# Handover from the backward retention phase to attention: more staging homes for the prepared Q/K/V pairs, and earlier staging of head 0's keys and queries

A Trainium2 kernel in raw Bass, reviewed for correctness before it was run.

## The reference

~~~python
import jax, jax.numpy as jnp
from jax import lax
import numpy as np
D_MODEL = 1024
BATCH = 1
SEQ = 2048
DEPTH = 1
DEC_BATCH = 1
DEC_SEQ = 512
PAST_LEN = 128
MIX_WIDTH = D_MODEL
RET_WIDTH = MIX_WIDTH // 2
RET_HEADS = 4
RET_DK = RET_WIDTH // RET_HEADS
RET_DV = RET_WIDTH // RET_HEADS
RET_CHUNK = 128
MLA_HEADS = 8
MLA_D_NOPE = 64
MLA_D_ROPE = 32
MLA_D_V = (MIX_WIDTH - RET_WIDTH) // MLA_HEADS
MLA_Q_LORA = D_MODEL // 4
MLA_KV_LORA = D_MODEL // 8
MLA_BLOCK_Q = 128
N_EXPERTS = 16
EXPERT_FF = D_MODEL
EC_CAPACITY_FACTOR = 2
ROPE_BASE = 10000.0
LN_EPS = 1e-5
RMS_EPS = 1e-6
DN_ALPHA = (2.0 * DEPTH) ** 0.25
DN_BETA = (8.0 * DEPTH) ** -0.25
IN_COLS = 4 * RET_WIDTH + MLA_Q_LORA + MLA_KV_LORA + MLA_D_ROPE
kernel_name = "hymba_retnet_mla_ec_moe_encoder"
def layer_norm(x, w, b):
    xf = x.astype(jnp.float32)
    mu = jnp.mean(xf, axis=-1, keepdims=True)
    var = jnp.mean(jnp.square(xf - mu), axis=-1, keepdims=True)
    return ((xf - mu) * lax.rsqrt(var + LN_EPS) * w.astype(jnp.float32) + b.astype(jnp.float32)).astype(x.dtype)
def rms_norm(x, w):
    xf = x.astype(jnp.float32)
    ms = jnp.mean(jnp.square(xf), axis=-1, keepdims=True)
    return (xf * lax.rsqrt(ms + RMS_EPS) * w.astype(jnp.float32)).astype(x.dtype)
def rope(x):
    S, d = x.shape[1], x.shape[-1]
    inv = 1.0 / (ROPE_BASE ** (jnp.arange(0, d, 2, dtype=jnp.float32) / d))
    ang = jnp.arange(S, dtype=jnp.float32)[:, None] * inv[None, :]
    shape = (S,) + (1,) * (x.ndim - 3) + (d // 2,)
    cos = jnp.cos(ang).reshape(shape)
    sin = jnp.sin(ang).reshape(shape)
    xf = x.astype(jnp.float32)
    x1, x2 = xf[..., : d // 2], xf[..., d // 2:]
    return jnp.concatenate([x1 * cos - x2 * sin, x2 * cos + x1 * sin], axis=-1).astype(x.dtype)
def retention_one_direction(q, k, v, log_gamma, strict):
    B, H, S, dk = q.shape
    dv = v.shape[-1]
    C = RET_CHUNK
    n = S // C
    qc = q.reshape(B, H, n, C, dk)
    kc = k.reshape(B, H, n, C, dk)
    vc = v.reshape(B, H, n, C, dv)
    pos = jnp.arange(C, dtype=jnp.float32)
    diff = pos[:, None] - pos[None, :]
    mask = (diff > 0) if strict else (diff >= 0)
    decay = jnp.where(mask[None], jnp.exp(log_gamma[:, None, None] * jnp.maximum(diff, 0.0)[None]), 0.0)
    scores = jnp.einsum('bhncd,bhnmd->bhncm', qc, kc) * decay[None, :, None]
    o_intra = jnp.einsum('bhncm,bhnme->bhnce', scores, vc)
    k_w = jnp.exp(log_gamma[:, None] * (C - 1 - pos)[None, :])
    kv = jnp.einsum('bhncd,bhnce->nbhde', kc * k_w[None, :, None, :, None], vc)
    chunk_decay = jnp.exp(log_gamma * C)[None, :, None, None]
    def step(state, kv_c):
        return chunk_decay * state + kv_c, state
    _, prev = lax.scan(step, jnp.zeros((B, H, dk, dv), q.dtype), kv)
    q_w = jnp.exp(log_gamma[:, None] * (pos + 1.0)[None, :])
    o_cross = jnp.einsum('bhncd,nbhde->bhnce', qc * q_w[None, :, None, :, None], prev)
    return (o_intra + o_cross).reshape(B, H, S, dv)
def bidirectional_retention(q, k, v, log_gamma_fwd, log_gamma_bwd):
    fwd = retention_one_direction(q, k, v, log_gamma_fwd, False)
    flip = lambda t: jnp.flip(t, axis=2)
    bwd = flip(retention_one_direction(flip(q), flip(k), flip(v), log_gamma_bwd, True))
    return fwd + bwd
def mla_attention(q_nope, q_rope, k_nope, k_rope, v):
    B, S, H, _ = q_nope.shape
    nb = S // MLA_BLOCK_Q
    scale = (MLA_D_NOPE + MLA_D_ROPE) ** -0.5
    def to_blocks(t):
        return jnp.moveaxis(t.reshape((B, nb, MLA_BLOCK_Q) + t.shape[2:]), 1, 0)
    def block(args):
        qn, qr = args
        s = (jnp.einsum('bqhd,bkhd->bhqk', qn, k_nope)
             + jnp.einsum('bqhd,bkd->bhqk', qr, k_rope)).astype(jnp.float32) * scale
        p = jax.nn.softmax(s, axis=-1).astype(v.dtype)
        return jnp.einsum('bhqk,bkhd->bqhd', p, v)
    out = lax.map(block, (to_blocks(q_nope), to_blocks(q_rope)))
    return jnp.moveaxis(out, 0, 1).reshape(B, S, H * MLA_D_V)
def token_mixer(x, w_in, ret_decay_fwd, ret_decay_bwd, ret_gn_w, mla_q_norm_w, mla_w_uq,
                mla_kv_norm_w, mla_w_ukv, mla_out_norm_w, w_out):
    B, S, _ = x.shape
    proj = x @ w_in
    sizes = [RET_WIDTH, RET_WIDTH, RET_WIDTH, RET_WIDTH, MLA_Q_LORA, MLA_KV_LORA, MLA_D_ROPE]
    offsets = np.cumsum(sizes)[:-1].tolist()
    rq, rk, rv, rg, cq, ckv, kr = jnp.split(proj, offsets, axis=-1)
    rq = rope(rq.reshape(B, S, RET_HEADS, RET_DK))
    rk = rope(rk.reshape(B, S, RET_HEADS, RET_DK)) * (RET_DK ** -0.5)
    rv = rv.reshape(B, S, RET_HEADS, RET_DV)
    to_bhsd = lambda t: jnp.transpose(t, (0, 2, 1, 3)).astype(jnp.float32)
    o = bidirectional_retention(to_bhsd(rq), to_bhsd(rk), to_bhsd(rv),
                                jax.nn.log_sigmoid(ret_decay_fwd.astype(jnp.float32)),
                                jax.nn.log_sigmoid(ret_decay_bwd.astype(jnp.float32)))
    o = jnp.transpose(o, (0, 2, 1, 3))
    mu = jnp.mean(o, axis=-1, keepdims=True)
    var = jnp.mean(jnp.square(o - mu), axis=-1, keepdims=True)
    o = ((o - mu) * lax.rsqrt(var + LN_EPS)).reshape(B, S, RET_WIDTH) * ret_gn_w.astype(jnp.float32)
    ret_out = jax.nn.silu(rg) * o.astype(x.dtype)
    q = (rms_norm(cq, mla_q_norm_w) @ mla_w_uq).reshape(B, S, MLA_HEADS, MLA_D_NOPE + MLA_D_ROPE)
    q_nope, q_rope = q[..., :MLA_D_NOPE], rope(q[..., MLA_D_NOPE:])
    kv = (rms_norm(ckv, mla_kv_norm_w) @ mla_w_ukv).reshape(B, S, MLA_HEADS, MLA_D_NOPE + MLA_D_V)
    k_nope, v = kv[..., :MLA_D_NOPE], kv[..., MLA_D_NOPE:]
    k_rope = rope(kr)
    mla_out = rms_norm(mla_attention(q_nope, q_rope, k_nope, k_rope, v), mla_out_norm_w)
    return jnp.concatenate([ret_out, mla_out], axis=-1) @ w_out
def expert_choice_moe(x2d, w_router, w_gate, w_up, w_down):
    n, D = x2d.shape
    cap = EC_CAPACITY_FACTOR * n // N_EXPERTS
    affinity = jax.nn.softmax((x2d @ w_router).astype(jnp.float32), axis=-1)
    gates, idx = lax.top_k(affinity.T, cap)
    xe = x2d[idx]
    h = jax.nn.silu(jnp.einsum('ecd,edf->ecf', xe, w_gate)) * jnp.einsum('ecd,edf->ecf', xe, w_up)
    ye = jnp.einsum('ecf,efd->ecd', h, w_down) * gates[..., None].astype(x2d.dtype)
    return jnp.zeros_like(x2d).at[idx.reshape(-1)].add(ye.reshape(-1, D))
def encoder_layer(x, w_in, ret_decay_fwd, ret_decay_bwd, ret_gn_w, mla_q_norm_w, mla_w_uq,
                  mla_kv_norm_w, mla_w_ukv, mla_out_norm_w, w_out, ln1_w, ln1_b,
                  w_router, w_gate, w_up, w_down, ln2_w, ln2_b):
    mix = token_mixer(x, w_in, ret_decay_fwd, ret_decay_bwd, ret_gn_w, mla_q_norm_w, mla_w_uq,
                      mla_kv_norm_w, mla_w_ukv, mla_out_norm_w, w_out)
    x = layer_norm(DN_ALPHA * x + mix, ln1_w, ln1_b)
    B, S, D = x.shape
    moe = expert_choice_moe(x.reshape(B * S, D), w_router, w_gate, w_up, w_down).reshape(B, S, D)
    return layer_norm(DN_ALPHA * x + moe, ln2_w, ln2_b)
def setup_inputs(seed: int = 0) -> dict:
    key = jax.random.key(seed)
    ks = jax.random.split(key, 24)
    f32 = jnp.float32
    nrm = lambda k, shape, scale: jax.random.normal(k, shape, f32) * scale
    decay_base = jnp.asarray(np.log(2.0 ** (5 + np.arange(RET_HEADS)) - 1.0), f32)
    return {
        "x_prompt": nrm(ks[0], (BATCH, SEQ, D_MODEL), 1.0),
        "x_sample": nrm(ks[1], (DEC_BATCH, DEC_SEQ, D_MODEL), 1.0),
        "w_in": nrm(ks[2], (DEPTH, D_MODEL, IN_COLS), D_MODEL ** -0.5),
        "ret_decay_fwd": decay_base[None] + nrm(ks[3], (DEPTH, RET_HEADS), 0.1),
        "ret_decay_bwd": decay_base[None] + nrm(ks[4], (DEPTH, RET_HEADS), 0.1),
        "ret_gn_w": 1.0 + nrm(ks[5], (DEPTH, RET_WIDTH), 0.01),
        "mla_q_norm_w": 1.0 + nrm(ks[6], (DEPTH, MLA_Q_LORA), 0.01),
        "mla_w_uq": nrm(ks[7], (DEPTH, MLA_Q_LORA, MLA_HEADS * (MLA_D_NOPE + MLA_D_ROPE)), MLA_Q_LORA ** -0.5),
        "mla_kv_norm_w": 1.0 + nrm(ks[8], (DEPTH, MLA_KV_LORA), 0.01),
        "mla_w_ukv": nrm(ks[9], (DEPTH, MLA_KV_LORA, MLA_HEADS * (MLA_D_NOPE + MLA_D_V)), MLA_KV_LORA ** -0.5),
        "mla_out_norm_w": 1.0 + nrm(ks[10], (DEPTH, MLA_HEADS * MLA_D_V), 0.01),
        "w_out": nrm(ks[11], (DEPTH, MIX_WIDTH, D_MODEL), MIX_WIDTH ** -0.5 * DN_BETA),
        "ln1_w": 1.0 + nrm(ks[12], (DEPTH, D_MODEL), 0.01),
        "ln1_b": nrm(ks[13], (DEPTH, D_MODEL), 0.01),
        "w_router": nrm(ks[14], (DEPTH, D_MODEL, N_EXPERTS), D_MODEL ** -0.5),
        "w_gate": nrm(ks[15], (DEPTH, N_EXPERTS, D_MODEL, EXPERT_FF), D_MODEL ** -0.5),
        "w_up": nrm(ks[16], (DEPTH, N_EXPERTS, D_MODEL, EXPERT_FF), D_MODEL ** -0.5),
        "w_down": nrm(ks[17], (DEPTH, N_EXPERTS, EXPERT_FF, D_MODEL), EXPERT_FF ** -0.5 * DN_BETA),
        "ln2_w": 1.0 + nrm(ks[18], (DEPTH, D_MODEL), 0.01),
        "ln2_b": nrm(ks[19], (DEPTH, D_MODEL), 0.01),
    }
def reference(x_prompt, x_sample, w_in, ret_decay_fwd, ret_decay_bwd, ret_gn_w, mla_q_norm_w, mla_w_uq,
              mla_kv_norm_w, mla_w_ukv, mla_out_norm_w, w_out, ln1_w, ln1_b, w_router, w_gate, w_up,
              w_down, ln2_w, ln2_b):
    y_prompt = x_prompt
    y_sample = x_sample
    for l in range(DEPTH):
        layer_params = (w_in[l], ret_decay_fwd[l], ret_decay_bwd[l], ret_gn_w[l], mla_q_norm_w[l], mla_w_uq[l],
                        mla_kv_norm_w[l], mla_w_ukv[l], mla_out_norm_w[l], w_out[l], ln1_w[l], ln1_b[l],
                        w_router[l], w_gate[l], w_up[l], w_down[l], ln2_w[l], ln2_b[l])
        y_prompt = encoder_layer(y_prompt, *layer_params)
        y_sample = encoder_layer(y_sample, *layer_params)
    return (y_prompt, y_sample)
_drawn_inputs = setup_inputs
def setup_inputs(seed=0):
    import zlib
    import numpy as np
    out = dict(_drawn_inputs(seed))
    spreads = {}
    factors = {'ret_gn_w': 8.0,
     'mla_q_norm_w': 8.0,
     'mla_kv_norm_w': 7.296,
     'mla_out_norm_w': 8.0,
     'ln1_w': 4.835,
     'ln1_b': 5.082,
     'ln2_w': 5.783,
     'ln2_b': 5.681}
    for name, (base, spread) in spreads.items():
        noise = np.random.default_rng([zlib.crc32(name.encode()), seed]).standard_normal(out[name].shape)
        drawn = base * np.exp(spread * noise) if base else spread * noise
        out[name] = __import__('jax').numpy.asarray(drawn.astype(out[name].dtype))
    for name, factor in factors.items():
        out[name] = (out[name] * factor).astype(out[name].dtype)
    return out
~~~

## The kernel before

This version passed the check below.

Parts that the change does not touch are left out, as marked.

~~~python
from contextlib import ExitStack
import concourse.bass as bass
from concourse import mybir
F32 = mybir.dt.float32
F32R = mybir.dt.float32r
BF16 = mybir.dt.bfloat16
F16 = mybir.dt.float16
I32 = mybir.dt.int32
ALU = mybir.AluOpType
ACT = mybir.ActivationFunctionType
AX = mybir.AxisListType.X
P = 128
D = 1024
DK = D // P
SEQ_P, SEQ_S = 2048, 512
T = SEQ_P + SEQ_S
NT = T // P
NTP = SEQ_P // P
RH, RD = 4, 128
RW = RH * RD
QL, KVL, KR = 256, 128, 32
LAT = QL + KVL + KR
MH, MN, MV = 8, 64, 64
E, FF = 16, 1024
CAP_P, CAP_S = 2 * SEQ_P // E, 2 * SEQ_S // E
ALPHA = 2.0 ** 0.25
LN_EPS, RMS_EPS = 1e-5, 1e-6
RSCALE = float(RD) ** -0.5
MSCALE = float(MN + KR) ** -0.5
C_ID, C_TRI, C_D1, C_D2 = 0, 128, 256, 384
C_POS = 512
C_KEEP = C_POS + 4
C_IOTA = C_KEEP + 2 * NT
C_TOK = C_IOTA + CAP_P
C_W = C_TOK + 2 * NT
def wait_from_one(eng, sem, n):
    if isinstance(n, int) and n <= 0:
        return
    eng.wait_ge(sem, n)
def wait_apart(eng, sem, n, passed):
    eng.wait_ge(sem, n).then_inc(passed, 1)
def mm3(pe, out, a, b, first, last):
    pe.matmul(out, a[0], b[0], start=first, stop=False)
    pe.matmul(out, a[0], b[1], start=False, stop=False)
# ... lines 45 to 53 left out
class Core:
# ... lines 55 to 58 left out
    def sem(self, name):
        self.counted.append(self.nc.alloc_semaphore(name))
        return self.counted[-1]
    def lasting_sem(self, name):
        self.lasting.append(self.nc.alloc_semaphore(name))
# ... lines 64 to 71 left out
def setup_phase(c, ctx):
    nc = c.nc
    gap = lambda n, width: ctx.enter_context(nc.sbuf_tensor(n, [P, width], F32))
    gap("gap_const", 32)
    c.const = ctx.enter_context(nc.sbuf_tensor("const", [P, C_W], F32))
    gap("gap_shared", 40)
    c.ident = c.const[:, C_ID:C_ID + P]
    c.shared = ctx.enter_context(nc.sbuf_tensor("shared", [P, 9 * D + DK], F32))
    c.psum = ctx.enter_context(nc.psum_tensor("psum", [P, 8, 512], F32))
    c.decayT = ctx.enter_context(nc.sbuf_tensor("decayT", [P, RH, P], F32))
    c.kw = ctx.enter_context(nc.sbuf_tensor("kw", [P, RH, 2], F32))
    c.qw = ctx.enter_context(nc.sbuf_tensor("qw", [P, 2, RH], F32))
    c.cd = ctx.enter_context(nc.sbuf_tensor("cd", [P, 2, RH], F32))
    c.lg = ctx.enter_context(nc.sbuf_tensor("lg", [P, 2, RH], F32))
    gap("gap_stages", 24)
def split_weights(c, ph, name, src, hi, lo, width, n_stage=2):
# ... lines 88 to 90 left out
    rows = src.rearrange("(k p) n -> k p n", p=P)
    def load(sp, first, past):
        for k in range(first, past):
            wait_from_one(sp, lo_made, k - n_stage + 1)
# ... lines 95 to 105 left out
def early_weights(c):
    W = RW + LAT
    return [c.shared[:, at:at + W] for at in (2 * W, 2 * W + 3 * RW, 2 * W + 6 * RW, 0, W)]
def retention_forward_phase(c):
    nc, d = c.nc, c.d
    W = 3 * RW
    d["xT"] = nc.dram_tensor("xT", (NT, P, 2, D), F32, kind="Internal").ap()
    with ExitStack() as ph:
        sb = lambda n, s, dt=F32: ph.enter_context(nc.sbuf_tensor(n, s, dt))
# ... lines 115 to 121 left out
        LN_STEPS, LOG_STEPS = 2 + 4, 1 + 20 + 4 + 3 + 5
        x = [c.shared[:, (6 + b) * D:(7 + b) * D] for b in range(2)]
        c.kept = ExitStack()
        c.kept.enter_context(nc.sbuf_tensor("gap_right", [P, 56], F32, side="right"))
        xT = c.last_xT = [c.kept.enter_context(nc.sbuf_tensor(f"xaT{b}", [P, 2, DK, P], F32R, side="right"))
# ... lines 127 to 151 left out
        B_Q, B_K, B_V = 2, 3, 4
        TURN_AFTER = 6
        FIRST_BANKS = (5, 6, 7)
        flat = lambda ap: ap.rearrange("p h e -> p (h e)")
        def per_tile(eng, body):
            body(0, 0)
            body(1, 1)
# ... lines 159 to 459 left out
def retention_backward_phase(c, latents):
# ... lines 461 to 464 left out
    big = c.big = c.w_then_q.enter_context(nc.sbuf_tensor("w_then_q", [P, DK * W], F32R))
    PREP0, NRAW = 5, 14
    LAST = NT + 5
    PREP_BANK = (6, 7, 0, 1)
    d["kn"] = nc.dram_tensor("kn", (2, MH * MN, T), F32, kind="Internal").ap()
    d["kr"] = nc.dram_tensor("kr", (2, KR, T), F32, kind="Internal").ap()
    d["qn"] = nc.dram_tensor("qn", (2, MH * MN, T), F32, kind="Internal").ap()
    d["qr"] = nc.dram_tensor("qr", (2, MH * KR, T), F32, kind="Internal").ap()
    d["v"] = nc.dram_tensor("v", (2, NT, P, MH * MV), F32, kind="Internal").ap()
    with ExitStack() as ph:
        sb = lambda n, s, dt=F32: ph.enter_context(nc.sbuf_tensor(n, s, dt))
        taken = [0]
        def shared(n):
            taken[0] += n
            return c.shared[:, taken[0] - n:taken[0]]
        w_hi, w_lo = big[:].rearrange("p (k n) -> p k n", k=DK), sb("wb_lo", [P, DK, W], F32R)
        ph.enter_context(c.kept)
        uq_hi, uq_lo = (t[:].rearrange("p a k n -> p a (k n)") for t in c.last_xT)
        raw_more = [shared(W)[:, 0:W] for b in range(2)] + [sb("wb_stage2", [P, W + 32])[:, 0:W]]
        rt = [sb(f"rope_kr{b}", [P, 2, KR]) for b in range(4)]
        rec = [shared(3 * RW).rearrange("p (a h e) -> p a h e", a=3, h=RH) for b in range(2)]
        decayed, weighted, o = (shared(RW).rearrange("p (h e) -> p h e", h=RH) for b in range(3))
# ... lines 487 to 489 left out
        lat = [sb(f"lat{b}", [P, LAT + 32])[:, 0:LAT] for b in range(2)]
        kr_rot, kr_rot2 = sb("kr_rot", [P, KR]), sb("kr_rot2", [P, KR])
        junk = sb("junk", [P, QL + KVL])
        bstat, mv = sb("bstat", [P, RH, 6]), sb("mv", [P, RH, 2])
        sq, var, rstd = sb("sq", [P, 2]), sb("var", [P, RH + 2]), sb("rstd", [P, RH + 2])
        root = sb("root", [P, RH + 2])
        lw = sb("lat_w", [P, 3])
        kr = [sb(f"kr_pair{b}", [KR, 2, P], F32R) for b in range(2)]
        turned2 = sb("q_turned2", [P, 512])
        pair2 = sb("pair2", [P, 2, 512], F32R)
        x_hi = [cq_hi[:, 1, b * D:(b + 1) * D].rearrange("p (k n) -> p k n", k=DK) for b in range(2)]
        x_lo = [cq_lo[:, 1, b * D:(b + 1) * D].rearrange("p (k n) -> p k n", k=DK) for b in range(2)]
        def x_parts(u):
            if u < 2:
                return [c.last_xT[(NT - 1 - u) % 2][:, a, :, :] for a in range(2)]
            return x_hi[u % 2], x_lo[u % 2]
        cq_ring = [[[t[:, 0, k * D + b * 512:k * D + (b + 1) * 512] for t in (cq_hi, cq_lo)] for b in range(2)]
                   for k in range(2)]
        ckv_ring = [[t[:, b * 512:(b + 1) * 512] for t in (ckv_hi, ckv_lo)] for b in range(2)]
        wk = [t[:, D:D + 512] for t in (ckv_hi, ckv_lo)]
        wv = [t[:, D + 512:2 * D] for t in (ckv_hi, ckv_lo)]
        pair = [cq_hi[:, :, 2 * D:T], cq_lo[:, :, 2 * D:T], pair2[:]]
        w_lo_space = w_lo[:].rearrange("p k n -> p (k n)")
        pair += [w_lo_space[:, D * b:D * (b + 1)].rearrange("p (a n) -> p a n", a=2) for b in range(5)]
        HOMES, LATE_HOMES = 8, (3, 4, 5, 6, 7, 2)
        cos_sin = [krT[:, b * D:(b + 1) * D].rearrange("p (a n) -> p a n", a=2) for b in range(2)]
        turned1 = krT[:, 2 * D:T]
        raw = [krT[:, 0:W], krT[:, W:2 * W], early[3], early[4], early[1], raw_more[2], early[0], early[2]]
        FIRST_RAW = (6, 4, 7, 2, 3, 0, 1, 5)
        raw_of, raw_before, raw_arrivals = [], [], []
        for k in range(NRAW):
            buf = FIRST_RAW[k] if k < DK else k % 3
            raw_before.append(max((m + 1 for m in range(k) if raw_of[m] == buf), default=0))
            raw_of.append(buf)
            raw_arrivals.append(16 * raw_of[len(early):].count(buf))
        x_in = [c.sem(f"b_x_in{b}") for b in range(2)]
        rt_in = [c.sem(f"b_rt_in{b}") for b in range(4)]
        rec_in = [c.sem(f"b_rec_in{b}") for b in range(2)]
        ret_out = [c.lasting_sem(f"b_ret_out{b}") for b in range(2)]
        raw_in = [c.sem(f"b_raw_in{b}") for b in range(6)]
        kr_out = [c.lasting_sem(f"b_kr_out{b}") for b in range(2)]
        cos_sin_in = [c.sem(f"b_cos_sin_in{b}") for b in range(2)]
        pair_out = [c.lasting_sem(f"b_pair_out{b}") for b in range(HOMES)]
        c.head0_in = c.lasting_sem("b_head0_in")
        c.stores_waited_later = ret_out + kr_out + pair_out + [c.head0_in]
        names = ("lw_in gate_projected lat_projected crossed gated squared rooted "
                 "cross_weighted o_made stats aggregated var_made rstd_made normed ret_made state_decayed state_made "
# ... lines 537 to 543 left out
        tile = lambda u: NT - 1 - u
        at_block = lambda u: slice((3 - u % 4) * P, (4 - u % 4) * P)
        def prep_bank(n):
            return PREP_BANK[n % len(PREP_BANK)]
        def preps(u):
            return (u - PREP0) // 4, (u - PREP0) % 4
        def kinds(step):
            return ["V", "K", "Q", "R" if step % 2 else "r"]
        all_items = [(u, what) for u in range(PREP0, LAST) for what in kinds(preps(u)[1])]
        item_no = {key: n for n, key in enumerate(all_items)}
        pair_no = {key: n for n, key in enumerate([key for key in all_items if key[1] != "r"])}
        def uq_parts(k, dst):
# ... lines 556 to 558 left out
            for g in range(2):
                hh = h + g
                parts.append((src[:, g, :, 0:MN], dst[:, :, hh * MN:(hh + 1) * MN]))
                for a in range(2):
                    at = 512 + 256 * a + KR * hh
                    parts.append((src[:, g, :, MN + KR * a:MN + KR * (a + 1)], dst[:, :, at:at + KR]))
            return parts
        home, uses, used = {}, {}, [0] * HOMES
        for (u, what), n in pair_no.items():
            late = n - pair_no.get((NT + 1, "V"))
            home[n] = n % 3 if late < 0 else LATE_HOMES[late % len(LATE_HOMES)]
            uses[n] = used[home[n]]
            used[home[n]] += 1
        def wait_stored(eng, u, what):
            last = pair_no[u, what]
            for b in range(HOMES):
                stores = sum(1 for n in range(last + 1) if home[n] == b)
                wait_from_one(eng, pair_out[b], 16 * stores)
        def wait_all_stored(eng):
            for b in range(2):
                eng.wait_ge(ret_out[b], 16 * (NT // 2))
                eng.wait_ge(kr_out[b], 16 * (NT // 2))
            for b in range(HOMES):
                eng.wait_ge(pair_out[b], 16 * used[b])
        c.wait_all_stored = wait_all_stored
        def wait_records_stored(eng):
            for b in range(2):
                eng.wait_ge(c.rec_out[b], 16 * (NT // 2))
        def wait_home(eng, n):
            if home[n] > 2:
                eng.wait_ge(s["lat_projected"], NT)
            wait_from_one(eng, pair_out[home[n]], 16 * uses[n])
        with nc.Block(no_gpsimd_drain=True) as block:
            @block.sync
            def _(sp):
                def load_x(u):
                    if u >= 2:
                        for a, dst in ((0, x_hi[u % 2]), (1, x_lo[u % 2])):
# ... lines 597 to 614 left out
                def load_cos_sin(i):
                    if i >= 2:
                        sp.wait_ge(s["rope_turned"], 4 * (i - 1))
                    b = i % 2
                    cols = slice((NB - 1 - i) * 512, (NB - i) * 512)
                    for a in range(2):
                        for g in range(4):
                            sp.dma_start(cos_sin[b][KR * g:KR * (g + 1), a, :], d["rope_qT"][KR * a:KR * (a + 1), cols]
                                         ).then_inc(cos_sin_in[b], 16)
                def store_pair(u, what):
                    i, step = preps(u)
                    tb = NB - 1 - i
# ... lines 627 to 636 left out
                    sp.wait_ge(s["pair_lo_made"], n + 1)
                    sp.dma_start(dst, pair[home[n]].bitcast(F32)).then_inc(pair_out[home[n]], 16)
                for k in range(len(early), DK):
                    load_raw(k)
# ... lines 641 to 647 left out
                for u in range(LAST):
# ... lines 649 to 672 left out
                    if 2 <= u <= NT + 1:
                        t = tile(u - 2)
                        sp.wait_ge(s["kr_hi_made"], u - 1)
                        sp.wait_ge(s["kr_lo_made"], u - 1)
                        sp.dma_start(d["kr"][:, :, t * P:(t + 1) * P].rearrange("a r n -> r a n"), kr[u % 2][:].bitcast(F32)
                                     ).then_inc(kr_out[u % 2], 16)
                    if u >= PREP0:
                        for what in ("V", "K", "Q"):
                            store_pair(u, what)
                store_pair(LAST - 1, "R")
            @block.gpsimd
            def _(g):
                g.wait_ge(s["lat_projected"], NT)
                for b in range(2):
                    g.wait_ge(kr_out[b], 16 * (NT // 2))
                wait_stored(g, NT + 1, "K")
                k_hi, q_hi = cq_hi[:, 1, :], big[:, 0:T]
                KQ, first = MN + KR, slice(0, 512)
                g.dma_start(k_hi[0:MN, :].bitcast(F32), d["kn"][0, 0:MN, :]).then_inc(c.head0_in, 16)
                g.dma_start(k_hi[MN:KQ, :].bitcast(F32), d["kr"][0]).then_inc(c.head0_in, 16)
                wait_stored(g, NT + 1, "Q")
                g.dma_start(q_hi[0:MN, first].bitcast(F32), d["qn"][0, 0:MN, first]).then_inc(c.head0_in, 16)
                wait_stored(g, NT + 2, "R")
                g.dma_start(q_hi[MN:KQ, first].bitcast(F32), d["qr"][0, 0:KR, first]).then_inc(c.head0_in, 16)
            @block.tensor
            def _(pe):
                def project_gate(u, half):
                    xh, xl = x_parts(u)
                    for k in range(4 * half, 4 * half + 4):
                        ins = mm3(pe, ps[:, 2, :], (xh[:, k, :], xl[:, k, :]),
                                  (w_hi[:, k, 0:RW], w_lo[:, k, 0:RW]), k == 0, k == DK - 1)
                    if half == 1:
                        ins.then_inc(s["gate_projected"], 1)
                def project_lat(u, half):
                    xh, xl = x_parts(u)
                    for k in range(4 * half, 4 * half + 4):
                        ins = mm3(pe, ps[:, 3, 0:LAT], (xh[:, k, :], xl[:, k, :]),
                                  (w_hi[:, k, RW:W], w_lo[:, k, RW:W]), k == 0, k == DK - 1)
                    if half == 1:
                        ins.then_inc(s["lat_projected"], 1)
                def prepare(u, what):
                    i, step = preps(u)
                    b = i % 2
                    n = item_no[u, what]
                    if n >= len(PREP_BANK):
                        u2, what2 = all_items[n - len(PREP_BANK)]
                        if what2 in ("r", "R"):
                            pe.wait_ge(s["rope_turned"], u2 - PREP0 + 1)
                        else:
                            pe.wait_ge(s["pair_lo_made"], pair_no[u2, what2] + 1)
                    out = ps[:, prep_bank(n), :]
                    if what == "V":
                        if step == 0:
                            pe.wait_ge(s["lat_lo_made"], 4 * i + 4)
                            pe.wait_ge(s["w_lo_made"], NRAW)
                        cols = slice(step * P, (step + 1) * P)
                        ins = mm3(pe, out, (ckv_ring[b][0][:, cols], ckv_ring[b][1][:, cols]), wv, True, True)
                    elif what == "K":
                        cols = slice(step * P, (step + 1) * P)
                        ins = mm3(pe, out, (wk[0][:, cols], wk[1][:, cols]), ckv_ring[b], True, True)
# ... lines 733 to 791 left out
            def _(a):
# ... lines 793 to 800 left out
                        dst = ckv_hi[:, D:2 * D].rearrange("p (a h e) -> p a h e", a=2, h=MH)[:, :, 4 * h4:4 * h4 + 4, :]
                        for z in range(2):
                            ins = a.activation(dst[:, z], src[:, z], ACT.Copy)
                        ins.then_inc(s["w_hi_made"], 1)
                    else:
                        for src, dst in uq_parts(k, uq_hi):
                            ins = a.activation(dst, src, ACT.Copy)
                        ins.then_inc(s["w_hi_made"], 1)
                def take_hi(u, what):
                    n, m = item_no[u, what], pair_no[u, what]
                    a.wait_ge(s["filled"], n + 1)
                    wait_home(a, m)
                    a.activation(pair[home[m]][:, 0, :], ps[:, prep_bank(n), :], ACT.Copy).then_inc(s["pair_hi_made"], 1)
                for k in range(DK):
                    split_hi(k)
                wait_records_stored(a)
                for u in range(LAST):
                    now, before, prep = u < NT, 1 <= u <= NT, u >= PREP0
                    b = u % 2
                    if prep:
                        take_hi(u, "V")
                    if now:
                        a.wait_ge(s["gate_projected"], u + 1)
                        if u >= 2:
                            a.wait_ge(ret_out[b], 16 * (u // 2))
# ... lines 826 to 828 left out
                    if before:
# ... lines 830 to 840 left out
                        if u >= 3:
                            a.wait_ge(kr_out[1 - b], 16 * ((u - 1) // 2))
                        a.activation(kr[1 - b][:, 0, :], ps[0:KR, 5, 3 * P:4 * P], ACT.Copy
                                     ).then_inc(s["kr_hi_made"], 1)
                    if prep:
# ... lines 846 to 850 left out
                        a.activation(junk[:, QL:QL + KVL], ps[:, 3, QL:QL + KVL], ACT.Square, accum_out=sq[:, 1:2]
                                     ).then_inc(s["squared"], 1)
                        a.wait_ge(s["var_made"], u + 1)
                        wait_from_one(a, s["rstd_made"], u)
                        a.activation(root[:], var[:], ACT.Sqrt).then_inc(s["rooted"], 1)
                    if u < 3:
                        split_hi(DK + 2 * u)
                        split_hi(DK + 2 * u + 1)
                    if prep and preps(u)[1] % 2:
                        m = pair_no[u, "R"]
                        a.wait_ge(s["rope_summed"], (u - PREP0) // 2 + 1)
                        wait_home(a, m)
                        a.activation(pair[home[m]][:, 0, :], turned1, ACT.Copy).then_inc(s["pair_hi_made"], 1)
            @block.vector
            def _(v):
                def split_lo(k):
                    v.wait_ge(s["w_hi_made"], k + 1)
                    if k < DK:
                        v.tensor_tensor(w_lo[:, k, :], raw[raw_of[k]], w_hi[:, k, :].bitcast(F32), ALU.subtract
                                        ).then_inc(s["w_lo_made"], 1)
                    elif k < DK + 2:
                        h4 = k - DK
                        src = raw[k % 3][:, 0:512].rearrange("p (h a e) -> p a h e", h=4, a=2)
                        his, los = (t[:, D:2 * D].rearrange("p (a h e) -> p a h e", a=2, h=MH)[:, :, 4 * h4:4 * h4 + 4, :]
                                    for t in (ckv_hi, ckv_lo))
# ... lines 876 to 878 left out
                    else:
                        for (src, hi), (_, lo) in zip(uq_parts(k, uq_hi), uq_parts(k, uq_lo)):
                            ins = v.tensor_tensor(lo, src, hi.bitcast(F32), ALU.subtract)
                        ins.then_inc(s["w_lo_made"], 1)
                def take_lo(u, what):
                    n, m = item_no[u, what], pair_no[u, what]
                    v.wait_ge(s["pair_hi_made"], m + 1)
                    v.tensor_tensor(pair[home[m]][:, 1, :], ps[:, prep_bank(n), :], pair[home[m]][:, 0, :].bitcast(F32),
                                    ALU.subtract).then_inc(s["pair_lo_made"], 1)
                for b in range(2):
# ... lines 889 to 893 left out
                for u in range(LAST):
# ... lines 895 to 977 left out
                    if prep:
                        i, step = preps(u)
                        n = (u - PREP0) // 2
                        what = kinds(step)[3]
                        v.wait_ge(s["filled"], item_no[u, what] + 1)
                        if step == 0:
                            v.wait_ge(cos_sin_in[i % 2], 128 * (i // 2 + 1))
# ... lines 985 to 990 left out
                        else:
# ... lines 992 to 994 left out
                            v.wait_ge(s["rope_turned"], u - PREP0 + 1)
                            v.tensor_tensor(turned1, turned1, turned2[:], ALU.add).then_inc(s["rope_summed"], 1)
                            m = pair_no[u, what]
                            v.wait_ge(s["pair_hi_made"], m + 1)
                            v.tensor_tensor(pair[home[m]][:, 1, :], turned1, pair[home[m]][:, 0, :].bitcast(F32), ALU.subtract
                                            ).then_inc(s["pair_lo_made"], 1)
NB = T // 512
SLOTS = 4 * 8 + 2
UNITS = 4 * 8 + 2
BLOCK_OF = [j // 8 for j in range(SLOTS)]
PREP_MISC = 2 * NB + 3 + 1
# ... lines 1006 to 1034 left out
def attention_phase(c, latents):
# ... lines 1036 to 1038 left out
    KQ = MN + KR
    AHEAD = 14
    LATE = 2
    FIRST = AHEAD - LATE
    FIRST_ROW_AT = 10
    TOTAL = MH * SLOTS
    d["max_row"] = nc.dram_tensor("max_row", (2, 512), F32, kind="Internal").ap()
    starts = [(h * SLOTS + 8 * qb, h, qb) for h in range(MH) for qb in range(NB)]
    with ExitStack() as ph:
        sb = lambda n, s, dt=F32: ph.enter_context(nc.sbuf_tensor(n, s, dt))
# ... lines 1049 to 1051 left out
        VW = 2 * MV + 2
# ... lines 1053 to 1074 left out
        AHEAD_LOADS = {SLOTS * (n // 2 + 1) + 22 + 2 * (n % 2): n for n in range(DK)}
        FIRST_CAT = SLOTS * (MH - 1) + 20
# ... lines 1077 to 1082 left out
        NBH = NB * MH
# ... lines 1084 to 1087 left out
        WHOLE = NBH - 2
# ... lines 1089 to 1094 left out
        for g0, h, qb in starts:
            adds_before.append(n_adds)
            n_adds += 7 if qb < 4 else 1
        def wait_p_free(eng, g):
            if g >= 4:
                n = block_no(g - 4)
                eng.wait_ge(s["mixed"], g - 3)
                eng.wait_ge(s["p_added"], adds_before[n] + max(g - 4 - starts[n][0], 1))
        def unit_bank(n):
            return (5, 0, 2)[n % 3] if n < FIRST else 5
        c.free_ended(c.stores_waited_later + c.o_out)
        with nc.Block(no_gpsimd_drain=True) as block:
            @block.sync
            def _(sp):
                def load(h, i):
                    b, w = h % 2, i // 3 if i < 6 else i - 6
                    rows, rot, heads = slice(MN * h, MN * (h + 1)), slice(KR * h, KR * (h + 1)), slice(MV * h, MV * (h + 1))
                    arrived = (hi_in, lo_in)[w][b]
                    if i in (0, 3):
                        sp.dma_start(kT[b][w][0:MN, :].bitcast(F32), d["kn"][w, rows, :]).then_inc(arrived, 16)
                    elif i in (1, 4):
                        sp.dma_start(qT[b][w][0:MN, :].bitcast(F32), d["qn"][w, rows, :]).then_inc(arrived, 16)
                    elif i in (2, 5):
                        sp.dma_start(qT[b][w][MN:KQ, :].bitcast(F32), d["qr"][w, rot, :]).then_inc(arrived, 16)
                    else:
                        sp.dma_start(vals[b][:, :, MV * (1 - w):MV * (2 - w)].bitcast(F32),
                                     d["v"][w, :, :, heads].rearrange("t p e -> p t e")).then_inc(v_in[b], 16)
                def load_shared(b, w):
                    sp.dma_start(kT[b][w][MN:KQ, :].bitcast(F32), d["kr"][w]).then_inc((hi_in, lo_in)[w][b], 16)
                def turn_row(n):
                    _, h, qb = starts[n]
                    dst = qT[h % 2][0][KQ:KQ + 1, 512 * qb:512 * (qb + 1)].bitcast(F32).rearrange("o (q p) -> o q p", q=4)
                    by_tile = d["max_row"][n % 2].rearrange("(p q) -> q p", q=4).unsqueeze(0)
                    sp.wait_ge(s["mx4_made"], n + 1)
                    sp.dma_start(d["max_row"][n % 2].rearrange("(p q) -> p q", q=4), mx4[n % 2][:].bitcast(F32)
                                 ).then_inc(row_out[n % 2], 16)
                    sp.wait_ge(row_out[n % 2], 16 * ((n + 1) // 2))
                    sp.dma_start(dst, by_tile, allow_slow_non_contiguous=True).then_inc(row_in[n % 2], 16)
                def store_out(n):
                    g0, h, qb = starts[n]
                    sp.wait_ge(s["o_made"], n + 1)
                    sp.dma_start(d["o"][4 * qb:4 * qb + 4, :, h, :].rearrange("t p e -> p t e"), o[n % 2][:]
                                 ).then_inc(o_out[n % 2], 16)
                def load_queries(cols, arrived):
                    sp.dma_start(qT[0][0][0:MN, cols].bitcast(F32), d["qn"][0, 0:MN, cols]).then_inc(arrived, 16)
                    sp.dma_start(qT[0][0][MN:KQ, cols].bitcast(F32), d["qr"][0, 0:KR, cols]).then_inc(arrived, 16)
                load_queries(slice(512, T), rest_in)
                load_shared(0, 1)
                for i in range(3, 6):
                    load(0, i)
                for g in range(-AHEAD, TOTAL + 3):
                    h, j = g // SLOTS, g % SLOTS
                    if g in row_slot:
                        if row_slot[g] > 0:
                            turn_row(row_slot[g])
                        else:
                            c.wait_all_stored(sp)
                            for i in range(6, 8):
                                load(0, i)
                            for w in range(2):
                                load_shared(1, w)
# ... lines 1156 to 1169 left out
                        sp.wait_ge(s["mixed"], h * SLOTS)
                    if g >= 0 and h < MH - 1 and j % 2 == 1 and 3 <= j < 19:
                        load(h + 1, (j - 3) // 2)
                sp.wait_ge(ahead_in, 16 * (DK + 3))
            def arrivals(h):
                return 64 + (h // 2) * 48
            @block.tensor
            def _(pe):
                def unit(n):
                    h, j = n // SLOTS, n % SLOTS
                    b, qb, r = h % 2, BLOCK_OF[j], j % 8
                    if n == 0:
                        pe.wait_ge(c.head0_in, 64)
                    elif j == 0:
                        pe.wait_ge(hi_in[b], arrivals(h) - (64 if b == 0 else 0))
                    if n == 8:
                        pe.wait_ge(rest_in, 32)
                    wait_from_one(pe, s["unit_reduced"], n if n >= FIRST else n - 2)
                    wait_from_one(pe, s["o_summed"], sum(1 for g in turn_slot if g + AHEAD <= n))
                    for z in range(2):
                        if qb < 4:
                            qt, kb = 4 * qb + r // 2, 2 * (r % 2) + z
                        else:
                            qt, kb = NTP + 2 * r + z, 4
                        ins = pe.matmul(ps[:, unit_bank(n) + z, :], qT[b][0][0:KQ, qt * P:(qt + 1) * P],
                                        kT[b][0][0:KQ, kb * 512:(kb + 1) * 512], start=True, stop=True)
                    ins.then_inc(s["unit_scored"], 1)
                def turn_first_row():
# ... lines 1198 to 1275 left out
                    if g + AHEAD < TOTAL and g not in turn_slot:
                        unit(g + AHEAD)
                    if 0 <= g < TOTAL:
                        mix(g)
                    if g + AHEAD < TOTAL and g in turn_slot:
                        unit(g + AHEAD)
            @block.scalar
            def _(a):
                def exponentials(g):
                    a.wait_ge(s["scored"], g + 1)
                    src = ps[:, 2 * (g % 2):2 * (g % 2) + 2, :]
                    wait_p_free(a, g)
                    a.activation(p_hi[g % 4], src, ACT.Exp, scale=MSCALE).then_inc(s["hi_made"], 1)
                    a.wait_ge(s["hi_made"], g + 1)
                    a.activation(src, src, ACT.Exp, scale=MSCALE).then_inc(s["raw_made"], 1)
                def take_out(n):
                    a.wait_ge(s["mixed"], last_of[n] + 1)
                    wait_from_one(a, s["out_turned"], n - 1)
                    a.activation(o_b[n % 2][:], ps[0:MV + 1, 7, :], ACT.Copy)
                    a.activation(o_a[n % 2][:], ps[:, 4, :], ACT.Copy).then_inc(s["o_taken"], 1)
                def take_first(n):
                    a.wait_ge(s["p_added_up"], n + 1)
                    wait_from_one(a, s["out_turned"], n - 1)
                    a.activation(pieces[n % 2][0][:], added_up[n % 2][:], ACT.Copy).then_inc(s["first_made"], 1)
                def take_second(n):
# ... lines 1301 to 1308 left out
                a.wait_ge(s["first_row_turned"], 1)
                a.activation(qT[0][0][KQ:KQ + 1, 0:512], ps[0:1, 7, :], ACT.Copy).then_inc(s["first_row_taken"], 1)
                for g in range(-AHEAD, TOTAL + 3):
                    if g - 1 in last_of:
# ... lines 1313 to 1316 left out
                        take_second(second_slot[g])
                    if g in turn_slot:
                        take_half(turn_slot[g])
                    if 0 <= g + LATE < TOTAL:
                        exponentials(g + LATE)
            @block.gpsimd
            def _(g):
                parts = [(ones[:, 0:2], 1.0)]
                for b in range(2):
                    parts += [(kT[b][0][KQ:KQ + 1, :], -1.0), (kT[b][1][KQ:KQ + 1, :], 0.0), (qT[b][1][KQ:KQ + 1, :], 0.0),
                              (vals[b][:, :, 2 * MV:2 * MV + 2], 1.0)]
                for n, (part, value) in enumerate(parts):
                    if n == 5:
                        c.wait_all_stored(g)
                    wait_from_one(g, s["constant_rows"], n)
                    g.memset(part.bitcast(F32), value).then_inc(s["constant_rows"], 1)
                g.memset(ones_bf[:], 1.0).then_inc(s["ones_set"], 1)
                def take_rest(n):
                    g.wait_ge(s["first_made"], n + 1)
                    g.tensor_tensor(added_up[n % 2][:], added_up[n % 2][:], pieces[n % 2][0][:], ALU.subtract
                                    ).then_inc(s["rest_made"], 1)
                def take_third(n):
                    g.wait_ge(s["second_made"], n + 1)
                    wait_from_one(g, s["out_turned"], n - 1)
                    g.tensor_tensor(pieces[n % 2][2][:], added_up[n % 2][:], pieces[n % 2][1][:], ALU.subtract
# ... lines 1342 to 1428 left out
def output_phase(c, aff):
    nc, d, ps = c.nc, c.d, c.psum
    with ExitStack() as ph:
        sb = lambda n, s, dt=F32: ph.enter_context(nc.sbuf_tensor(n, s, dt))
# ... lines 1433 to 1467 left out
        LAST = NT - 1
# ... lines 1469 to 1471 left out
        acc_rows = d["acc"].rearrange("(t p) n -> t p n", p=P)
        def per_tile(eng, body):
            for u in range(4):
                body(u, u % 2)
# ... lines 1476 to 1880 left out
def moe_phase(c, slot_no, vals):
    nc, d, ps = c.nc, c.d, c.psum
    CH = 2048
    SL = CAP_P + CAP_S
    ST = [(0, P), (1, P), (2, CAP_S)]
    STEPS, CHUNKS = 6, 12
    NF = FF // P
    TURNS = [(0, 3), (0, 6), (1, 1), (1, 3), (1, 5), (1, 7), (2, 1), (2, 3)]
    Y_BANK = [[4, 5, 6], [0, 1, 3]]
    T_BANK = [7, 2]
    FIRST_BANK = [7, 4, 5, 6, 1, 3, 7, 4]
    NTZ = NT + 2
    BITS = 30
    PIECE, PIECES_FROM = 256, 12
    ROWS_P = 96
    BIG = 4096.0
# ... lines 1897 to 1899 left out
    with ExitStack() as ph:
        sb = lambda n, s, dt=F32: ph.enter_context(nc.sbuf_tensor(n, s, dt))
# ... lines 1902 to 1908 left out
        LO = SL + CAP_S
# ... lines 1910 to 1951 left out
        HOME = [0, 1, 2, 3, 4, 5, 3, 4, 5, 6, 7, 8, 0, 1, 2, 9, 10, 11, 12, 13, 3, 4, 5]
        xg = halves[5:8]
        last = E - 1
        NB_ROWS, NALL = NT + 3, NT + 6
        NEARLY, NLOADED, NSTEPS = 6, 9, 14
        ADD_SLOT = {(0, 0): 15, (0, 1): 17, (0, 2): 18, (1, 0): 20, (1, 1): 21, (1, 2): 22}
        PART_SLOT = [ADD_SLOT[0, 2] - 1, ADD_SLOT[1, 2] - 1]
# ... lines 1959 to 1982 left out
        def rows_early(e):
            return isinstance(e, int) and e == E - 2
        def experts(eng, body):
            body(0, True)
            with eng.Fori(1, E - 2) as e:
# ... lines 1988 to 1997 left out
        def shaped(tile, n):
            return tile.rearrange("p (k f) -> p k f", k=8 if n < 8 else 4)
        def wait_rows_stored(eng):
            for b in range(2):
                eng.wait_ge(c.x1_stored[b], 32 * (NT // 2))
        with nc.Block(no_gpsimd_drain=True) as block:
            @block.sync
# ... lines 2005 to 2273 left out
            def _(a):
# ... lines 2275 to 2311 left out
                def ahead(e, step, more):
# ... lines 2313 to 2315 left out
                    elif more:
                        used(a, e, step)
                        make_hi(e + 1, step - 4)
                def used(eng, e, step):
                    if step < 4:
                        eng.wait_ge(s["up_scored"], e * NF + (2 * step + 2))
                    else:
                        eng.wait_ge(s["y_scored"], e * 6 + 3 * (step - 3))
                def add_up(i):
                    if i < NT:
# ... lines 2326 to 2705 left out
def build(nc, shapes, phases=99):
    d = {}
    for name, shape in shapes.items():
        d[name] = nc.dram_tensor("in_" + name, shape, F32, kind="ExternalInput").ap()
    d["out"] = nc.dram_tensor("out", (T, D), F32, kind="ExternalOutput").ap()
    d["ret"] = nc.dram_tensor("ret", (NT, P, RW), F32, kind="Internal").ap()
    d["o"] = nc.dram_tensor("o", (NT, P, MH, MV), F32, kind="Internal").ap()
    d["x1"] = nc.dram_tensor("x1", (T, D), F32, kind="Internal").ap()
    d["acc"] = nc.dram_tensor("acc", (T, D), F32, kind="Internal").ap()
    d["rec"] = nc.dram_tensor("rec", (NT, P, 3 * RW), F32, kind="Internal").ap()
    c = Core(nc, d)
    with ExitStack() as ctx:
# ... lines 2718 to 2720 left out
        if phases >= 2:
            c.clear_semaphores()
            kv_side = ctx.enter_context(ExitStack())
            lat = [kv_side.enter_context(nc.sbuf_tensor(n, sh, dt)) for n, sh, dt in (
# ... lines 2725 to 2731 left out
        if phases >= 4:
            aff, slot_no = (ctx.enter_context(nc.sbuf_tensor(n, [P, NT * E], F32)) for n in ("aff", "slot_no"))
            vals = ctx.enter_context(nc.sbuf_tensor("vals", [P, NT, E, 5], BF16))
# ... lines 2735 to 2799 left out
~~~

## The change

The change shortens the handover between the backward retention phase and attention. Four more staging homes for prepared hi/lo pairs are cut from the weight buffer `big` once its weights are dead, so late pairs wait less for their stores. The hi parts of head 0's newest query columns, and of rows `0:MN` of its newest key columns, are copied on chip by the scalar engine instead of making a round trip through DRAM. The gpsimd queue fetches the older 2048 key columns as soon as their stores have landed, and attention's new waits are only for the homes its buffers overlap.

~~~diff
--- before.py
+++ after.py
@@ -510,9 +510,11 @@
         wv = [t[:, D + 512:2 * D] for t in (ckv_hi, ckv_lo)]
         pair = [cq_hi[:, :, 2 * D:T], cq_lo[:, :, 2 * D:T], pair2[:]]
         w_lo_space = w_lo[:].rearrange("p k n -> p (k n)")
         pair += [w_lo_space[:, D * b:D * (b + 1)].rearrange("p (a n) -> p a n", a=2) for b in range(5)]
-        HOMES, LATE_HOMES = 8, (3, 4, 5, 6, 7, 2)
+        pair += [big[:, T + D * b:T + D * (b + 1)].rearrange("p (a n) -> p a n", a=2) for b in range(4)]
+        HOMES, LATE_HOMES = 12, (3, 4, 5, 6, 7, 8, 9, 10, 11, 2)
+        k_first, q_first = cq_hi[:, 1, 0:512], big[:, 0:512]
         cos_sin = [krT[:, b * D:(b + 1) * D].rearrange("p (a n) -> p a n", a=2) for b in range(2)]
         turned1 = krT[:, 2 * D:T]
         raw = [krT[:, 0:W], krT[:, W:2 * W], early[3], early[4], early[1], raw_more[2], early[0], early[2]]
         FIRST_RAW = (6, 4, 7, 2, 3, 0, 1, 5)
@@ -580,8 +582,12 @@
                 eng.wait_ge(kr_out[b], 16 * (NT // 2))
             for b in range(HOMES):
                 eng.wait_ge(pair_out[b], 16 * used[b])
         c.wait_all_stored = wait_all_stored
+        def wait_homes_stored(eng, homes):
+            for b in homes:
+                eng.wait_ge(pair_out[b], 16 * used[b])
+        c.wait_homes_stored = wait_homes_stored
         def wait_records_stored(eng):
             for b in range(2):
                 eng.wait_ge(c.rec_out[b], 16 * (NT // 2))
         def wait_home(eng, n):
@@ -682,19 +688,16 @@
                 store_pair(LAST - 1, "R")
             @block.gpsimd
             def _(g):
                 g.wait_ge(s["lat_projected"], NT)
-                for b in range(2):
-                    g.wait_ge(kr_out[b], 16 * (NT // 2))
-                wait_stored(g, NT + 1, "K")
-                k_hi, q_hi = cq_hi[:, 1, :], big[:, 0:T]
-                KQ, first = MN + KR, slice(0, 512)
-                g.dma_start(k_hi[0:MN, :].bitcast(F32), d["kn"][0, 0:MN, :]).then_inc(c.head0_in, 16)
-                g.dma_start(k_hi[MN:KQ, :].bitcast(F32), d["kr"][0]).then_inc(c.head0_in, 16)
-                wait_stored(g, NT + 1, "Q")
-                g.dma_start(q_hi[0:MN, first].bitcast(F32), d["qn"][0, 0:MN, first]).then_inc(c.head0_in, 16)
-                wait_stored(g, NT + 2, "R")
-                g.dma_start(q_hi[MN:KQ, first].bitcast(F32), d["qr"][0, 0:KR, first]).then_inc(c.head0_in, 16)
+                k_hi, KQ = cq_hi[:, 1, :], MN + KR
+                first, rest = slice(0, 512), slice(512, T)
+                wait_stored(g, NT - 3, "K")
+                g.dma_start(k_hi[0:MN, rest].bitcast(F32), d["kn"][0, 0:MN, rest]).then_inc(c.head0_in, 16)
+                for cols, tiles_left in ((rest, 4), (first, 0)):
+                    for b in range(2):
+                        g.wait_ge(kr_out[b], 16 * ((NT - tiles_left) // 2))
+                    g.dma_start(k_hi[MN:KQ, cols].bitcast(F32), d["kr"][0][:, cols]).then_inc(c.head0_in, 16)
             @block.tensor
             def _(pe):
                 def project_gate(u, half):
                     xh, xl = x_parts(u)
@@ -809,8 +812,10 @@
                 def take_hi(u, what):
                     n, m = item_no[u, what], pair_no[u, what]
                     a.wait_ge(s["filled"], n + 1)
                     wait_home(a, m)
+                    if u == NT + 1 and what in ("K", "Q"):
+                        a.activation((k_first if what == "K" else q_first)[0:MN, :], ps[0:MN, prep_bank(n), :], ACT.Copy)
                     a.activation(pair[home[m]][:, 0, :], ps[:, prep_bank(n), :], ACT.Copy).then_inc(s["pair_hi_made"], 1)
                 for k in range(DK):
                     split_hi(k)
                 wait_records_stored(a)
@@ -859,8 +864,10 @@
                     if prep and preps(u)[1] % 2:
                         m = pair_no[u, "R"]
                         a.wait_ge(s["rope_summed"], (u - PREP0) // 2 + 1)
                         wait_home(a, m)
+                        if u == NT + 2:
+                            a.activation(q_first[MN:MN + KR, :], turned1[0:KR, :], ACT.Copy)
                         a.activation(pair[home[m]][:, 0, :], turned1, ACT.Copy).then_inc(s["pair_hi_made"], 1)
             @block.vector
             def _(v):
                 def split_lo(k):
@@ -1139,9 +1146,11 @@
                     sp.dma_start(qT[0][0][0:MN, cols].bitcast(F32), d["qn"][0, 0:MN, cols]).then_inc(arrived, 16)
                     sp.dma_start(qT[0][0][MN:KQ, cols].bitcast(F32), d["qr"][0, 0:KR, cols]).then_inc(arrived, 16)
                 load_queries(slice(512, T), rest_in)
                 load_shared(0, 1)
-                for i in range(3, 6):
+                load(0, 3)
+                c.wait_homes_stored(sp, (8, 9, 10))
+                for i in range(4, 6):
                     load(0, i)
                 for g in range(-AHEAD, TOTAL + 3):
                     h, j = g // SLOTS, g % SLOTS
                     if g in row_slot:
@@ -1178,9 +1187,9 @@
                 def unit(n):
                     h, j = n // SLOTS, n % SLOTS
                     b, qb, r = h % 2, BLOCK_OF[j], j % 8
                     if n == 0:
-                        pe.wait_ge(c.head0_in, 64)
+                        pe.wait_ge(c.head0_in, 48)
                     elif j == 0:
                         pe.wait_ge(hi_in[b], arrivals(h) - (64 if b == 0 else 0))
                     if n == 8:
                         pe.wait_ge(rest_in, 32)
@@ -1284,8 +1293,10 @@
                 def exponentials(g):
                     a.wait_ge(s["scored"], g + 1)
                     src = ps[:, 2 * (g % 2):2 * (g % 2) + 2, :]
                     wait_p_free(a, g)
+                    if g == 2:
+                        c.wait_homes_stored(a, (10, 11))
                     a.activation(p_hi[g % 4], src, ACT.Exp, scale=MSCALE).then_inc(s["hi_made"], 1)
                     a.wait_ge(s["hi_made"], g + 1)
                     a.activation(src, src, ACT.Exp, scale=MSCALE).then_inc(s["raw_made"], 1)
                 def take_out(n):
@@ -1325,8 +1336,10 @@
                 for b in range(2):
                     parts += [(kT[b][0][KQ:KQ + 1, :], -1.0), (kT[b][1][KQ:KQ + 1, :], 0.0), (qT[b][1][KQ:KQ + 1, :], 0.0),
                               (vals[b][:, :, 2 * MV:2 * MV + 2], 1.0)]
                 for n, (part, value) in enumerate(parts):
+                    if n == 3:
+                        c.wait_homes_stored(g, (8, 9, 10))
                     if n == 5:
                         c.wait_all_stored(g)
                     wait_from_one(g, s["constant_rows"], n)
                     g.memset(part.bitcast(F32), value).then_inc(s["constant_rows"], 1)
~~~

## The check

The check is the build for the chip, then a run in the instruction-level simulator with its race detector on. The run must end, and the outputs must be finite and agree with the reference within bounds. The ways it can end:

A. it passes
B. a data race: two accesses to the same memory (SBUF, PSUM or DRAM) that nothing orders, a PSUM bank conflict among them
C. a semaphore race: a wait that different increments can meet, or an increment or clear that is not ordered with a wait and can change what the wait sees
D. deadlock or hang: instructions wait on each other for ever, whether the build finds the cycle, the simulator stops, or the run times out
E. NaN or inf turns up in an output or on the way
F. wrong values: finite, but they differ from the reference by more than the check allows
G. a read of memory that was never written or still holds another tile's data, or an access out of bounds
H. the build refuses the kernel: no space, an operand or instruction that the hardware rules do not allow, or a check of the builder such as low-precision accumulation
I. the chip stops the program with an error

## The review, before the run

Constants: NT = 20, PREP0 = 5, LAST = 25, D = 1024, T = 2560. Each block of four steps makes 3+4+3+4 = 14 pairs, so there are 70 pairs and `pair_no[NT+1,"V"]` is 56.

**Early key load against home 0 (least trusted).** The load writes `k_hi[0:MN, rest]`, which is `cq_hi[0:64, 1, 512:2560]`. Home 0 is `cq_hi[:, :, 2*D:T]`, so its lo half is `cq_hi[:, 1, 2048:2560]`, the last 512 columns of that destination.

The rule `home[n] = n % 3 if late < 0` keeps home 0 in use for every n below 56 divisible by 3. After pair 43, which is `(NT-3,"K")`, home 0 takes n = 45, 48, 51 and 54. Pair 54 is Q at u = 20.

The gpsimd queue now waits for only two things. The first is `lat_projected >= NT`. The second is `wait_stored(g, NT - 3, "K")`, which for home 0 means 15 stores (n = 0, 3, ..., 42), or 240 on `pair_out[0]`. Home 0 is used 19 times before the late homes begin, so 304 would be needed.

`lat_projected` does not close the gap. It reaches 20 at tile u = 19. The scalar engine squares that tile's latents from bank 3 in trip 19, before it takes pair 54 in trip 20. So both waits can be met before pair 54 exists.

Vector's `take_lo` then writes `pair[0][:, 1, :]`, and sync stores it. Neither waits on `head0_in`. The DMA write, vector's write and the store's read of the same bytes are therefore unordered. Besides the race, K columns 2048:2560 of head 0, or Q of pair 54 in DRAM, could be corrupted. The `kr` load into `k_hi[MN:KQ, rest]` overlaps the same columns, and its `kr_out` waits say nothing about home 0.

The old code waited `wait_stored(g, NT + 1, "K")`, which covered every pair up to 57 and so all uses of homes 0 and 1.

**Secondary loss.** That old wait also carried completion of the last home 0 and home 1 stores into attention. The late homes omit 0 and 1, so no visible wait on `pair_out[0]` or `pair_out[1]` covers the stores of pairs 54 and 55 before attention's early writes. The memset of `kT[0][0][KQ:KQ+1, :]` lands in home 0's columns, and it comes before the `n == 3` wait.

**DRAM content.** K at step 0 covers heads 0 and 1, and u = 17 is block 3, step 0. The early load's source rows are therefore stored for tokens 512 to 2559. `kr_out` at 128 on each semaphore covers 16 tiles, and 160 covers 20. Safe.

**New homes.** Homes 8 to 11 cover `big` columns 2560 to 6656, and 7424 exist. `wait_home` holds them for `lat_projected`. Fourteen late pairs over ten homes use 3 to 6 twice, and the `uses` counts handle that.

**On-chip copies.** K and Q at u = 21 and R at u = 22 land in homes 4, 5 and 9, so each copy follows the `lat_projected` wait. `k_first` and `q_first` avoid every home. The following `pair_hi_made` increment follows the extra copy in the scalar queue, so PSUM and `turned1` are not reused early. Partitions 0:32 to 64:96 start on quadrant boundaries.

**Attention waits.** Homes 8, 9 and 10 meet columns T:2T, consistent with `qT[0][1]` there. Sync waits before `load(0, 4)` and gpsimd before part 3, the right memset. The wait on 10 and 11 at `g == 2` suits p buffers after 2T; that layout is not shown.

**Counts.** Three DMAs raise `head0_in` to 48, matching `pe.wait_ge(c.head0_in, 48)`. Stores to one home are serialised by `wait_home`, so their thresholds are unambiguous. No cycle appears: the early load needs only earlier stores.

**Build and numerics.** Four more lasting semaphores carry a slight allocation risk. The direct hi copy uses the same fp32r conversion as the staged one.

Chances: A 5%, B 86%, C 2%, D 1%, E 1%, F 3%, G 1%, H 1%, I 0%.

Forecast: B

## The result

The version failed with a data race.

~~~text
RaceCondition: Single-core race (core 0)
WRITE(cq_hi) without proper synchronization with prior op READ(cq_hi) that updates b_pair_out0 to 272, but this WRITE only waited on b_pair_out0 >= 240. Both are SDMA packets (numbered per (queue, engine) ring, over the whole run, in the order their producers registered them): prior is packets on HWDGE queue of SP (qSPDynamicHW) engines 0,1,2,3,4,5,6,7,8,9,10,11,12,13,14,15 (#295 on engine 0); current is packets on SWDGE queue 0 (qPoolDynamic) engines 0,1,2,3,4,5,6,7,8,9,10,11,12,13,14,15 (#0 on engine 0): different DMA queues, and nothing but a waited semaphore orders packets across queues. R [cut]
Prior Instruction I-1886 :  SP DMACopy wait:S[b_pair_lo_made]>=49 out=[dt.float32@qr_set+512:[[2560, 128], [655360, 2], [1, 512]]] in=[dt.float32@cq_hi_set+2048:[[5120, 128], [2560, 2], [1, 512]]] queue=qSPDynamicHW mode=Copy oob_is_err=True cce_op=AluOpType.bypass single_packet=False ant_dge_precooked=True  update:S[b_pair_out0]+=16
Current Instruction I-1976 :  PL DMACopy wait:S[b_pair_out2]>=224 out=[dt.float32@cq_hi_set+3072:[[5120, 64], [1, 2048]]] in=[dt.float32@kn_set+512:[[2560, 64], [1, 2048]]] queue=qPoolDynamic mode=Copy oob_is_err=True cce_op=AluOpType.bypass single_packet=False ant_dge_precooked=False  update:S[b_head0_in]+=16
~~~

## The repair

A later version passed the same check. Against the failing version:

~~~diff
--- before.py
+++ after.py
@@ -684,22 +684,24 @@
                                      ).then_inc(kr_out[u % 2], 16)
                     if u >= PREP0:
                         for what in ("V", "K", "Q"):
                             store_pair(u, what)
                 store_pair(LAST - 1, "R")
             @block.gpsimd
             def _(g):
                 g.wait_ge(s["lat_projected"], NT)
                 k_hi, KQ = cq_hi[:, 1, :], MN + KR
-                first, rest = slice(0, 512), slice(512, T)
                 wait_stored(g, NT - 3, "K")
-                g.dma_start(k_hi[0:MN, rest].bitcast(F32), d["kn"][0, 0:MN, rest]).then_inc(c.head0_in, 16)
-                for cols, tiles_left in ((rest, 4), (first, 0)):
+                for cols, tiles_left in ((slice(512, 2 * D), 4), (slice(2 * D, T), 4), (slice(0, 512), 0)):
+                    if cols.stop == T:
+                        wait_homes_stored(g, (0,))
+                    if tiles_left:
+                        g.dma_start(k_hi[0:MN, cols].bitcast(F32), d["kn"][0, 0:MN, cols]).then_inc(c.head0_in, 16)
                     for b in range(2):
                         g.wait_ge(kr_out[b], 16 * ((NT - tiles_left) // 2))
                     g.dma_start(k_hi[MN:KQ, cols].bitcast(F32), d["kr"][0][:, cols]).then_inc(c.head0_in, 16)
             @block.tensor
             def _(pe):
                 def project_gate(u, half):
                     xh, xl = x_parts(u)
                     for k in range(4 * half, 4 * half + 4):
                         ins = mm3(pe, ps[:, 2, :], (xh[:, k, :], xl[:, k, :]),
@@ -1182,19 +1184,19 @@
                 sp.wait_ge(ahead_in, 16 * (DK + 3))
             def arrivals(h):
                 return 64 + (h // 2) * 48
             @block.tensor
             def _(pe):
                 def unit(n):
                     h, j = n // SLOTS, n % SLOTS
                     b, qb, r = h % 2, BLOCK_OF[j], j % 8
                     if n == 0:
-                        pe.wait_ge(c.head0_in, 48)
+                        pe.wait_ge(c.head0_in, 80)
                     elif j == 0:
                         pe.wait_ge(hi_in[b], arrivals(h) - (64 if b == 0 else 0))
                     if n == 8:
                         pe.wait_ge(rest_in, 32)
                     wait_from_one(pe, s["unit_reduced"], n if n >= FIRST else n - 2)
                     wait_from_one(pe, s["o_summed"], sum(1 for g in turn_slot if g + AHEAD <= n))
                     for z in range(2):
                         if qb < 4:
                             qt, kb = 4 * qb + r // 2, 2 * (r % 2) + z
~~~

## Which parts matter

Each of these was run through the same check:

- only the part of the repair at lines 693 to 696 (from `first, rest = slice(0, 512), slice(512, T)`) of the failing version: failed with a semaphore race ("SemaphoreRace: PE (I-6049) waits for semaphore $180 b_head0_in >= 48, which can be met by Pool (I-1976) (incremented it to 16), Pool (I-1979) (incremented it to 32), Pool (I-1981) (incremented it to 48) and also by Pool (I-1981) (incremented it to 48), Pool (I-1984) (incremented it to 64), Pool (I-1987) (incremented it to 80): on hardware the wait may pass after either.")
- only the part of the repair at lines 1191 to 1191 (from `pe.wait_ge(c.head0_in, 48)`) of the failing version: failed with a data race, as before

## Why

The fault is the early key load on the gpsimd queue: `g.dma_start(k_hi[0:MN, rest].bitcast(F32), d["kn"][0, 0:MN, rest])`, behind `wait_stored(g, NT - 3, "K")`. Its destination overlaps a staging home that is still in use.

`k_hi` is `cq_hi[:, 1, :]` and `rest` is columns 512 to 2559. Home 0 is `cq_hi[:, :, 2*D:T]`, columns 2048 to 2559 of both halves. The last 512 columns of the load are therefore home 0's lo half. The tool prints the same geometry. The load writes from `cq_hi_set+3072` for 2048 elements, up to element 5120. The store reads two 512-element runs, at 2048 and at 2048 + 2560 = 4608, so they share elements 4608 to 5119.

The wait counts too few stores. Each block of four steps makes 14 pairs, so block 3 (u = 17 to 20) holds pairs 42 to 55, and `(NT - 3, "K")` is pair 43. Up to pair 43, home 0 holds pairs 0, 3, ..., 42. That is 15 stores, or 240, which matches `b_pair_out0 >= 240`. The same rule gives home 2 14 stores, the printed `b_pair_out2]>=224`.

Home 0 stays in use until the late homes begin at pair 56. Pairs 45, 48, 51 and 54 still go there, 19 uses or 304 in all. The prior instruction waits `b_pair_lo_made]>=49`, so it stores pair 48, the R pair of u = 18. That is home 0's 17th store and raises the semaphore to 17 × 16 = 272. Its destination `qr_set+512` agrees, since block 3 covers tokens from 512. The load may therefore overwrite home 0 while that store reads it.

The old `wait_stored(g, NT + 1, "K")` reached pair 57 and so covered every use of home 0. The change moved the wait earlier because the DRAM source is ready by then. The destination is not.

The repair cuts the columns at 2*D. Columns 512 to 2047 of that half lie outside home 0 and still load early. Before columns 2048 to 2559 the queue runs `wait_homes_stored(g, (0,))`, which waits for 304. No later pair uses home 0, because `LATE_HOMES` omits it. The `kr` load, which overlapped home 0 on partitions 64 to 95, is split and held in the same way. This orders the accesses, so it is a cure and not a silencing.

The other line, `pe.wait_ge(c.head0_in, 80)`, follows from the split. There are now five DMAs (`kn` and `kr` for each of two column ranges, then `kr` for the first 512), and 5 × 16 = 80. The part runs decide this. With the column split alone, the data race is no longer what the check reports. It stops on a semaphore race, because `b_head0_in >= 48` can be met by different sets of the five increments. With the wait of 80 alone, the data race stays. The split, with its wait for home 0, removes the reported fault, and the new count is needed to make the split sound.

The evidence does not settle why the checker named the store that reaches 272 and not the one that reaches 256, which the wait of 240 does not cover either. No output values from the failing version are shown.

## On a chip

Yes, by the code and the Trainium skill's page "DMA: Bandwidth & Descriptors", which says that DMAs issued from different engines share the same 16 DMA engines and that only a waited completion semaphore orders them. The load could replace home 0's lo half before a store has read it, spoiling prepared values in DRAM, or a later lo write such as pair 54's could overwrite head 0's loaded keys in columns 2048 to 2559. No chip run is shown.

## The review in hindsight

The forecast was right, and the cause was named before the run. The deciding step was to intersect the new DMA's destination with the list of homes ("its lo half is `cq_hi[:, 1, 2048:2560]`, the last 512 columns of that destination") and then count home 0's stores: 240 waited for against 304 needed. It also checked that `lat_projected` does not close the gap.

The review listed pairs 45, 48, 51 and 54 and worked out only 54. The tool stopped on pair 48's store. Both lie beyond the 15 stores waited for, so the cause is the same.

No run shown reports what the "Secondary loss" paragraph claims. By the code, the repair waits for its home 0 half directly, since `wait_homes_stored(g, (0,))` precedes the attention memsets on the same queue. Its home 1 half, pair 55, is not supported: the repaired version adds no wait for home 1 and passes. The lines that place attention's buffers are left out above, so that point could not be closed by reading.

## What to carry to other kernels

When a prefetch is moved earlier, check two conditions separately: that its source has been produced, and that every byte of its destination is free. A wait that proves the first may have been covering the second as well. Intersect the destination with every alias cut from the same buffer, and count that alias's uses to the last one, not to the pair the prefetch needs. If the load is then split, recompute the consumer's semaphore target, since an old total can be met by a different set of completions.
